# A change to a kernel

A Trainium2 kernel in Tile. Each change is traced through the code before it is run; then its result is given, and at the end why.

## The inputs

From the reference program:

~~~python
D_MODEL = 1024
BATCH = 1
SEQ = 1024
DEPTH = 1
DN_HEADS = 4
DN_HEAD_DIM = 128
DN_WIDTH = DN_HEADS * DN_HEAD_DIM
DN_CONV = 5
DN_CHUNK = 64
N_DIR = 2
SWA_Q_HEADS = 8
SWA_KV_HEADS = 2
SWA_HEAD_DIM = 64
SWA_WIDTH = SWA_Q_HEADS * SWA_HEAD_DIM
SWA_KV_WIDTH = SWA_KV_HEADS * SWA_HEAD_DIM
WINDOW = 128
BLOCK = 128
ROPE_THETA = 10000.0
EPS = 1e-6
MIX_WIDTH = DN_WIDTH + SWA_WIDTH
SPLITS = (DN_WIDTH, DN_WIDTH, DN_WIDTH, DN_WIDTH, N_DIR * DN_HEADS, N_DIR * DN_HEADS,
          SWA_WIDTH, SWA_KV_WIDTH, SWA_KV_WIDTH, SWA_WIDTH)
IN_WIDTH = 4 * DN_WIDTH + 2 * N_DIR * DN_HEADS + 2 * SWA_WIDTH + 2 * SWA_KV_WIDTH
GLA_HEADS = 4
GLA_DK = 64
GLA_DV = 128
GLA_GATE_RANK = 16
GLA_GATE_TAU = 16.0
GLA_CHUNK = 64
GLA_QK = GLA_HEADS * GLA_DK
GLA_V = GLA_HEADS * GLA_DV
ATTN_HEADS = 8
ATTN_HEAD_DIM = 64
ATTN_DIM = ATTN_HEADS * ATTN_HEAD_DIM
DILATED_PAIRS = ((128, 1), (512, 4), (2048, 16))
ATTN_BLOCK = 128
MIX_WIDTH_2 = GLA_V + ATTN_DIM
D_FF = 2816
N_MOD = 6
def setup_inputs(seed=0):
    out = dict(first_inputs(seed))
    for name, value in second_inputs(seed + 1).items():
        if name != "x":
            out[name + "_2"] = value
    return out
def setup_inputs(seed=0):
    import zlib
    import numpy as np
    out = dict(_drawn_inputs(seed))
    spreads = {}
    factors = {'norm_w': 4.099,
     'dn_out_norm_w': 6.542,
     'swa_q_norm_w': 8.0,
     'swa_k_norm_w': 8.0,
     'swa_sinks': 8.0,
     'norm1_g_2': 8.0,
     'gla_b_gate_2': 32.24,
     'gla_norm_g_2': 35.728,
     'q_norm_g_2': 33.474,
     'k_norm_g_2': 37.434,
     'norm2_g_2': 23.919,
     'conv_b_2': 26.539}
    for name, (base, spread) in spreads.items():
        noise = np.random.default_rng([zlib.crc32(name.encode()), seed]).standard_normal(out[name].shape)
        drawn = base * np.exp(spread * noise) if base else spread * noise
        out[name] = __import__('jax').numpy.asarray(drawn.astype(out[name].dtype))
    for name, factor in factors.items():
        out[name] = (out[name] * factor).astype(out[name].dtype)
    return out
~~~

## The kernel

This version passes the check below. Parts that the changes do not touch are left out, as marked.

~~~python
import re
import numpy as np
from contextlib import ExitStack
import concourse.bass as bass
import concourse.tile as tile
from concourse import mybir
from concourse._compat import with_exitstack
F32 = mybir.dt.float32
F32R = mybir.dt.float32r
BF16 = mybir.dt.bfloat16
I32 = mybir.dt.int32
U8 = mybir.dt.uint8
AF = mybir.ActivationFunctionType
ALU = mybir.AluOpType
AX = mybir.AxisListType
PSUM = bass.MemoryType.PSUM
DRAM = bass.MemoryType.DRAM
P = 128
S = 1024
H = 512
D = 1024
NK = 8
NB = 8
EPS = 1e-6
NEG = -1e30
DFF = 2816
NFF = DFF // P
BUFS_A = dict(wr=2, wh=6, wl=6, cv=4, acc=4, st=2, n1=4, n4=2, mb=1, tt=1, tmp=2)
BUFS_B = dict(qs=2, zs=2, ssb=6, pTs=3, yt=2, cmp=1, R=4, L=4, C=4, zt=2, ot=2, vn=2, S=4)
SWA_TAGS = ("qs", "zs", "ssb", "pTs", "yt")
SWA_RATE=0.6
ADA_A = 2
ADA_B = 2
NA = 48
BUFS_D = dict(vh=2, vl=1, tb=1, y=2, sp=2, qT=2, kT=2, ss=4, ph=2, pl=2, rd=1, yd=1)
BUFS_P = dict(wr=2, wh=8, wl=8, y=3, sq=1, st=2, gl=1)
BUFS_G = dict(e=4, sc=2, gv=2, gz=2, gj=1)
BUFS_F = dict(wr=2, wh=8, wl=8, u=1, xr=5)
ATT_P = 1.5
ATT_G = 1.0
G4 = [P, 4, P]
def bc(ap, n):
    return ap.unsqueeze(len(ap.shape)).to_broadcast(list(ap.shape) + [n])
def rep(ap, n):
    return ap.unsqueeze(1).to_broadcast([ap.shape[0], n] + list(ap.shape[1:]))
def run(g, n=None):
    while n is None or n > 0:
        if next(g, StopIteration) is StopIteration:
            return False
        n = n if n is None else n - 1
    return True
def merged(*gens):
    live = [iter(g) for g in gens]
    while live:
        for g in list(live):
            if not run(g, 1):
                live.remove(g)
            yield
def chained(*gens):
    for g in gens:
        yield from g
def merge(main, filler, ratio):
    due = 0.0
    for _ in main:
        due += ratio
        run(filler, int(due))
        due -= int(due)
@with_exitstack
def tile_two_blocks(ctx: ExitStack, tc: tile.TileContext, t, out, dbg=None, stop=None):
    nc = tc.nc
    dbg = dbg or {}
    V, A, G, T = nc.vector, nc.scalar, nc.gpsimd, nc.tensor
    dma = nc.sync.dma_start
    def pool(c, name, side=None, space=None):
        kw = dict(name=name, bufs=1)
        if side is not None:
            kw["side"] = side
        if space is not None:
            kw["space"] = space
        if space is not DRAM:
            kw["reuse_waits"] = "tile"
        return c.enter_context(tc.tile_pool(**kw))
# ... lines 83 to 86 left out
    def free(tag):
        if dbg or stop == "free":
            from concourse.tile import free_sbuf_bytes_per_partition as f
            print("FREE", tag, f(tc), [(p.name, p.current_size() // 128) for b, p in tc.pool_trace if b.op == "alloc" and not p._released])
    def dump(name, src):
        if name in dbg:
            dma(dbg[name], src)
    def dump_half(name, tiles):
        for h in range(2):
            if name in dbg:
                dma(dbg[name][:, h * H : (h + 1) * H], tiles[h])
    def load(pl, name, shape, src, dt=F32):
        tl = pl.tile(shape, dt, name=name, tag=name)
        dma(tl, src)
        return tl
    def scratch(name, shape):
        return dram.tile(shape, F32, name=name, tag=name)
    ident = load(cst, "ident", [P, P], t["ident"])
    ones = cst.tile([P, 1], F32, name="ones", tag="ones")
    V.memset(ones, 1.0)
    mods = cst.tile([P, 6, 8], F32, name="mods", tag="mods")
    silc = cst.tile([P, NK], F32, name="silc", tag="silc")
    def row(pl, name, n):
        return load(pl, name, [P, n], t[name].partition_broadcast(P))
    def rsqrt(dst, x, shape, tag, a=1.0, b=EPS):
        v = sm.tile(shape, F32, name=f"rv_{tag}", tag=f"rv_{tag}", bufs=2)
        ti = sm.tile(shape, I32, name=f"ri_{tag}", tag=f"ri_{tag}", bufs=2)
        u = sm.tile(shape, F32, name=f"ru_{tag}", tag=f"ru_{tag}", bufs=2)
        V.tensor_scalar(v, x, a, b, ALU.mult, ALU.add)
        V.tensor_scalar(ti, v.bitcast(I32), 1, None, ALU.logical_shift_right)
        V.tensor_scalar(dst.bitcast(I32), ti, -1.0, float(0x5F3759DF), ALU.mult, ALU.add)
        for _ in range(3):
            V.tensor_tensor(u, dst, dst, ALU.mult)
            V.scalar_tensor_tensor(u, u, -0.5, v, ALU.mult, ALU.mult)
            V.scalar_tensor_tensor(dst, u, 1.5, dst, ALU.add, ALU.mult)
        return v
    def hpage(name, dt=F32R, shape=None):
        return hp.tile(shape or [P, H], dt, name=name, tag="h", bufs=32)
    def split_to(src, name, hi=None, lo=None):
        hi = hpage(f"{name}h") if hi is None else hi
        lo = hpage(f"{name}l") if lo is None else lo
        A.activation(hi, src, AF.Copy)
        V.tensor_tensor(lo, src, hi.bitcast(F32), ALU.subtract)
        return hi, lo
    wctr = [0]
    def load_piece(page, src, shape):
        i = wctr[0]
        wctr[0] += 1
        raw, hi, lo = page("wr", f"wr{i}", shape), page("wh", f"wh{i}", shape, F32R), page("wl", f"wl{i}", shape, F32R)
        dma(raw, src)
        A.activation(hi, raw, AF.Copy)
        V.tensor_tensor(lo, raw, hi.bitcast(F32), ALU.subtract)
        return hi, lo
    def banks(c_, name, **bufs):
        pl = pool(c_, name, space=PSUM)
        return lambda tag, nm, shape=(P, H): pl.tile(list(shape), F32, name=nm, tag=tag, bufs=bufs[tag])
    def mm3(ps, ah, al, bh, bl, first, last):
        T.matmul(ps, ah, bh, start=first, stop=False)
        T.matmul(ps, ah, bl, start=False, stop=False)
        T.matmul(ps, al, bh, start=False, stop=last)
# ... lines 147 to 149 left out
            def steps(ws):
                for c in range(NB):
                    ps = pb("ps", f"{name}_{c}")
                    cols = slice((c % 4) * P, (c % 4 + 1) * P)
                    for k in range(NK):
                        hi, lo = src_[k][c // 4]
                        wh, wl = ws[k // 2]
                        mm3(ps[:, :n], hi[:, cols], lo[:, cols], wh[:, k % 2, :], wl[:, k % 2, :], k == 0, k == NK - 1)
                    evac(c, ps)
                    yield
# ... lines 160 to 162 left out
            def steps(ws):
                pss = []
                for h in range(2):
                    ps = pb("ps", f"{name}_{h}")
                    for k in range(NK):
                        wh, wl = ws[k // 4]
                        mm3(ps, wh[:, k % 4, :], wl[:, k % 4, :], src_[k][h][0], src_[k][h][1], k == 0, k == NK - 1)
                    pss.append(ps)
                    if h == 1:
                        evac(pss)
                    yield
            return loads, steps
        def project(jobs, ws):
            for i, (_, steps) in enumerate(jobs):
                nxt = [f() for f in jobs[i + 1][0]] if i + 1 < len(jobs) else None
                yield from steps(ws)
                ws = nxt
        return tm_job, fm_job, project
    def both(a, b):
        def steps(ws):
            n = len(a[0])
            s0, s1 = a[1](ws[:n]), b[1](ws[n:])
            for s_ in (s0, s1, s0, s1):
                for _ in range(4):
                    next(s_)
                    yield
            run(s0)
            run(s1)
        return a[0] + b[0], steps
    def fm_half(pp, w, hs, h, name, order=range(NK)):
        wh, wl = w
        ps = pp.tile([P, H], F32, name=name, tag="ps", bufs=8)
        for i, k in enumerate(order):
            mm3(ps, wh[:, k, :], wl[:, k, :], hs[k][h][0], hs[k][h][1], i == 0, i == NK - 1)
        return ps
    def norm_col(pb, accs, col, name):
        ps = pb(f"ssq_{name}", [P, 4])
        for c in range(4):
            for i, acc in enumerate(accs):
                T.matmul(ps[:, c : c + 1], acc[:, c * P : (c + 1) * P], ones, start=i == 0, stop=i == len(accs) - 1)
        rsqrt(col, ps, [P, 4], "n4", a=1.0 / D)
    def norm_row(pb, col, rows, name):
        ps = pb(f"rb_{name}")
        for c in range(4):
            cb = sm.tile([P, P], F32, name=f"cb_{name}{c}", tag="cb", bufs=2)
            V.tensor_copy(cb, col[:, c : c + 1].to_broadcast([P, P]))
            T.matmul(ps[:, c * P : (c + 1) * P], cb, ident, start=True, stop=True)
        A.activation(rows, ps, AF.Copy)
    def norm_half(pl, pp, acc, col, rows, name):
        pb = lambda nm, shape=(P, H): pp.tile(list(shape), F32, name=nm, tag="ps", bufs=8)
        norm_col(pb, acc, col, name)
        norm_row(pb, col, rows, name)
    def sq_sum(pl, accs, x, k, name):
        if k in (0, NK - 1):
            acc = pl.tile([P, H], F32, name=f"acc{name}{k}", tag="acc", bufs=4)
            accs.append(acc)
            A.activation(acc, x, AF.Square)
        else:
            sq = pl.tile([P, H], F32, name=f"sq_{name}{k}", tag="sq", bufs=2)
            A.activation(sq, x, AF.Square)
            G.tensor_tensor(accs[0], accs[0], sq, ALU.add)
    def out_proj(c_, wsrc, mix, resid, evac, gname, j, name, order, place):
        xp = pool(c_, f"x{name}", "right")
        wp = pool(c_, f"w{name}", "right")
        pp = pool(c_, f"pp{name}", space=PSUM)
        g = load(cst, gname, [P, NK], t[gname])
        gsc = cst.tile([P, NK], F32, name=f"gsc{name}", tag=f"gsc{name}")
        V.scalar_tensor_tensor(gsc, mods[:, j + 1, :], 1.0, g, ALU.add, ALU.mult)
        hs = [[None, None] for _ in range(NK)]
        tiles = {}
        for m in place:
            if m == "raw":
                raw0 = wp.tile([P, NK, P], F32, name=f"raw{name}0", tag="wr", bufs=2)
            else:
                tiles[m] = [wp.tile([P, NK, P], F32R, name=f"w{q}{name}{m}", tag=f"w{q}{m}") for q in "hl"]
        for h in range(2):
# ... lines 239 to 241 left out
            for m in range(NK):
                if h == 0:
                    wr = raw0 if m == 0 else wp.tile([P, NK, P], F32, name=f"raw{name}{m}", tag="wr", bufs=2)
# ... lines 245 to 248 left out
                xr = xp.tile([P, H], F32, name=f"xr{name}{h}{m}", tag="xr", bufs=12)
# ... lines 250 to 254 left out
            col = xp.tile([P, 4], F32, name=f"col{name}{h}", tag="col", bufs=2)
            rows = xp.tile([P, H], F32, name=f"rows{name}{h}", tag="rows", bufs=2)
# ... lines 257 to 265 left out
    def ada(page, pbank, js):
        for j in js:
            aac = page("aac", f"aac{j}")
            for k in range(NK):
                wa = page("wa", f"wa{j}_{k}") if k else aac
                dma(wa, t["w_ada_2"][j, k])
                A.activation(wa, wa, AF.Copy, scale=silc[:, k : k + 1])
                if k:
                    G.tensor_tensor(aac, aac, wa, ALU.add)
                yield
            ps = pbank(f"pada{j}", [P, 4])
            for i in range(4):
                T.matmul(ps[:, i : i + 1], aac[:, i * P : (i + 1) * P], ones, start=True, stop=True)
            md = mods[:, j // 2, 4 * (j % 2) : 4 * (j % 2) + 4]
            V.tensor_tensor(md, ps, md, ALU.add)
    zdram, szdram, kdram, vdram = (scratch(n, [S, 512]) for n in ("zdram", "szdram", "kdram", "vdram"))
    ydram = scratch("ydram", [512, S])
    qsdram = scratch("qsdram", [2, NB, P, 4 * P])
    mdram = scratch("mdram", [2, P * 2064])
    adram = scratch("adram", [NB, 2, P, 4 * P])
    cblk = scratch("cblk", [2, 2, P * 256])
    x1dram, x2dram = scratch("x1dram", [D, S]), scratch("x2dram", [D, S])
    mix = [[None, None] for _ in range(NK)]
    with ExitStack() as c1:
        pg = pool(c1, "pg1")
        pb = banks(c1, "ps1", ps=3, pt=3, pm=2)
        qk = [pg.tile([P, 2, S], F32, name=f"qk{h}", tag=f"qk{h}") for h in range(4)]
        def small(name, n, dt=F32):
            return pg.tile([P, NB, n], dt, name=name, tag=name)
# ... lines 295 to 299 left out
        rcol = pg.tile([P, NB], F32, name="rcol", tag="rcol")
        sv = pg.tile([P, NB, P], F32, name="sv", tag="sv")
        khh = [pg.tile([P, S], F32R, name=f"khh{g}", tag=f"khh{g}") for g in range(2)]
        klo = [pg.tile([64, S], F32R, name=f"klo{g}", tag=f"klo{g}") for g in range(2)]
        cw = pg.tile([P, 12, 5], F32, name="cw", tag="cw")
        smask = pg.tile([P, 3 * P], F32, name="smask", tag="smask")
        sinks = pg.tile([P, 8], F32, name="sinks", tag="sinks")
        tri = pg.tile([P, 4, P], F32, name="tri", tag="tri")
        trir = pg.tile([P, 2, P], F32R, name="trir", tag="trir")
        msk = pg.tile([P, 7, P], BF16, name="msk", tag="msk")
        onw = pg.tile([P, P], F32, name="onw", tag="onw")
        GT, LT, LE, GE = (tri[:, i, :] for i in range(4))
        GTr, LTr = trir[:, 0, :], trir[:, 1, :]
        groups = ([0, 7, 1, 6], [2, 5, 3, 4])
        def m_view(gi, ci):
            rows = mdram[gi].rearrange("(x r) -> x r", x=16)[4 * ci : 4 * ci + 4, : P * P]
            return rows.rearrange("h (p i) -> p h i", p=P)
        with ExitStack() as ca:
            ga = pool(ca, "ga", "right")
            rrow = ga.tile([P, S], F32, name="rrow", tag="rrow")
            def page(tag, name, shape=None, dt=F32):
                return ga.tile(shape or [P, H], dt, name=name, tag=tag, bufs=BUFS_A[tag])
# ... lines 322 to 325 left out
            def tables():
                for nm, scale in (("k", 1.0), ("q", 0.125)):
                    wr = page("st", f"nw{nm}", [P, P])
                    dma(wr, t[f"swa_{nm}_norm_w"].partition_broadcast(P))
                    for i in range(2):
                        tb = page("cv", f"tab{nm}{i}", [P, NB, 64])
                        dma(tb, t["rope"][:, i])
                        if scale == 1.0:
                            G.tensor_tensor(tb, tb, rep(wr[:, i * 64 : (i + 1) * 64], NB), ALU.mult)
                        else:
                            if i == 0:
                                A.activation(wr, wr, AF.Copy, scale=scale)
                            G.tensor_tensor(tb, tb, rep(wr[:, i * 64 : (i + 1) * 64], NB), ALU.mult)
                        tabs[nm, i] = tb
            def sums(y, n, Hn, ss, name):
                sq = page("acc", f"sq{name}", [P, n, Hn, 64])
                G.tensor_tensor(sq, y, y, ALU.mult)
                V.tensor_reduce(ss, sq, AX.X, ALU.add)
            def rotated(y, rr, n, Hn, c, nm, name):
                V.tensor_tensor(y, y, bc(rr, 64), ALU.mult)
                t1, t2 = page("acc", f"t1{name}", [P, n, Hn, 64]), page("acc", f"t2{name}", [P, n, Hn, 64])
                for i in range(n):
# ... lines 348 to 363 left out
            def kv_evac(c, ps):
                if c == 0:
                    norm_col(pbt, xacc[0], rcol[:, 0:4], "a0")
                    ys["ss"] = sm.tile([P, NB, 2], F32, name="ssk2", tag="ss2")
# ... lines 368 to 372 left out
                if c % 4 == 0:
                    ys[c // 4] = pg.tile([P, 4, 2, 64], F32, name=f"ky{c}", tag="wa", bufs=2)
# ... lines 375 to 378 left out
                if c == 7:
                    tables()
                    rr = sm.tile([P, NB, 2], F32, name="rrk2", tag="rr2")
# ... lines 382 to 391 left out
            def q_evac(g):
                def f(c, ps):
                    if c == 0:
                        ys["ss"] = sm.tile([P, NB, 4], F32, name=f"ssq{g}", tag="ss4", bufs=2)
# ... lines 396 to 401 left out
                    if c == 7:
                        rr = sm.tile([P, NB, 4], F32, name=f"rrq{g}", tag="rr4", bufs=2)
# ... lines 404 to 413 left out
            def evac_z(dst, g, nm):
                def f(c, ps):
                    zt = page("st", f"{nm}{g}_{c}", [P, 256])
                    A.activation(zt, ps[:, :256], AF.Silu, scale=rcol[:, c : c + 1])
                    dma(dst[c * P : (c + 1) * P, g * 256 : (g + 1) * 256], zt)
                return f
            def evac_dn(m):
                kind, hd = m // 4, m % 4
                def f(pss):
                    raw = [page("cv", f"raw{m}{h}", [P, H + 4]) for h in range(2)]
                    G.memset(raw[0][:, 0:2], 0.0)
# ... lines 425 to 553 left out
            def chunks(gi):
                for ci in range(4):
                    yield from m_chunk(gi, ci)
# ... lines 557 to 597 left out
            for i, f in enumerate(jobs[0][0]):
                for k in (2 * i, 2 * i + 1):
                    x_tile(0, k)
                ws0.append(f())
            for k in range(NK):
                x_tile(1, k)
# ... lines 604 to 607 left out
            ad = ada(
                lambda tag, nm: pg.tile([P, H], F32, name=nm, tag=tag, bufs=dict(aac=1, wa=2)[tag]), lambda nm, shape: pb("pm", nm, shape), range(4)
# ... lines 610 to 623 left out
        with ExitStack() as cb_:
            gb = pool(cb_, "gb", "right")
            gs = pool(cb_, "gs", "right")
            def page(tag, name, shape=None, dt=F32):
                return (gs if tag in SWA_TAGS else gb).tile(shape or G4, dt, name=name, tag=tag, bufs=BUFS_B[tag])
            def tiny(name, shape, bufs=3):
                return sm.tile(shape, F32, name=name, tag=re.sub(r"\d+", "", name), bufs=bufs)
            prog = [0]
            def swa():
                for b in range(NB):
                    for g in range(2):
                        kb0, kb1 = max(b - 1, 0), min(b + 2, NB)
                        n = (kb1 - kb0) * P
                        ks = slice(kb0 * P, kb1 * P)
                        mo = (kb0 - b + 1) * P
                        gs = slice(4 * g, 4 * g + 4)
                        nm_ = f"{b}{g}"
                        qst = page("qs", f"qs{nm_}", G4, F32R)
                        dma(qst.bitcast(F32), qsdram[g, b].rearrange("p (h d) -> p h d", h=4))
                        zt = page("zs", f"zs{nm_}", [P, 4, 64])
                        dma(zt, szdram[b * P : (b + 1) * P, g * 256 : (g + 1) * 256].rearrange("p (h d) -> p h d", h=4))
                        mx, den = tiny(f"wmx{nm_}", [P, 4]), tiny(f"wden{nm_}", [P, 4])
                        sts = []
                        for h in range(4):
                            pss = pb("pt", f"pss{nm_}{h}")
                            T.matmul(pss[:, :n], qst[:, h, :], khh[g][:, ks], start=True, stop=False)
                            T.matmul(pss[:, :n], qst[0:64, h, :], klo[g][:, ks], start=False, stop=True)
                            s_ = page("ssb", f"ssb{nm_}{h}", [P, 3 * P])
                            V.tensor_tensor_reduce(
                                out=s_[:, :n], in0=pss[:, :n], in1=smask[:, mo : mo + n], scale=1.0, scalar=NEG,
                                op0=ALU.add, op1=ALU.max, accum_out=mx[:, h : h + 1],
                            )
                            sts.append(s_)
                            yield
                        nm = tiny(f"wnm{nm_}", [P, 4])
                        V.tensor_tensor(mx, mx, sinks[:, gs], ALU.max)
                        V.tensor_scalar(nm, mx, -1.0, None, ALU.mult)
                        for h in range(4):
                            A.activation(sts[h][:, :n], sts[h][:, :n], AF.Exp, bias=nm[:, h : h + 1], accum_out=den[:, h : h + 1])
                        es = tiny(f"wes{nm_}", [P, 4])
                        V.tensor_tensor(es, sinks[:, gs], mx, ALU.subtract)
                        A.activation(es, es, AF.Exp)
                        V.tensor_tensor(den, den, es, ALU.add)
                        V.reciprocal(den, den)
                        G.tensor_tensor(zt, zt, bc(den, 64), ALU.mult)
                        yield
                        po = pb("pt", f"po{nm_}", [P, 4, 64])
                        pts = []
                        for i, kb in enumerate(range(kb0, kb1)):
                            pt = pb("pt", f"pT{nm_}{kb}", G4)
                            for h in range(4):
                                T.transpose(pt[:, h, :], sts[h][:, i * P : (i + 1) * P], ident)
                            pT = page("pTs", f"pTs{nm_}{kb}")
                            if kb % 2 == 0:
                                A.activation(pT, pt, AF.Copy)
                            else:
                                V.tensor_copy(pT, pt)
                            pts.append(pT)
                            yield
                        for h in range(4):
                            for i, kb in enumerate(range(kb0, kb1)):
                                T.matmul(po[:, h, :], pts[i][:, h, :], sv[:, kb, g * 64 : (g + 1) * 64], start=i == 0, stop=kb == kb1 - 1)
                        V.tensor_tensor(zt, zt, po, ALU.mult)
                        yield
                        pt = pb("pt", f"yp{nm_}", [P, 2, P])
                        for i in range(2):
                            T.transpose(pt[:, i, :], zt[:, 2 * i : 2 * i + 2, :].rearrange("p a b -> p (a b)"), ident)
                        yt = page("yt", f"yt{nm_}", [P, 2, P])
                        A.activation(yt, pt, AF.Copy)
                        dma(ydram[g * 256 : (g + 1) * 256, b * P : (b + 1) * P].rearrange("(i p) s -> p i s", p=P), yt)
                        prog[0] += 1
                        yield
            tw, odt = {}, {}
            def t_stage(gi):
                cs = groups[gi]
                cmp_ = page("cmp", f"cmp{gi}", [P, 2, 4, 64])
                for u in range(2):
                    dma(cmp_[:, u].rearrange("p a (h c) -> p (a h) c", c=16), cblk[gi, u].rearrange("(x p c) -> p x c", x=16, c=16))
                C, R, L, M = {}, {}, {}, {}
                for ci, c in enumerate(cs):
                    M[c] = hpage(f"M{c}", F32, G4)
                    dma(M[c], m_view(gi, ci))
                for ci, c in enumerate(cs):
                    def exp_(u, mk, dst, eng):
                        src = cmp_[:, u, ci, :].rearrange("p (h c) -> p h c", h=4).unsqueeze(2).to_broadcast([P, 4, 8, 16])
                        eng.tensor_tensor(
                            dst.rearrange("p h (n c) -> p h n c", c=16), src, rep(msk[:, mk, :].rearrange("p (n c) -> p n c", c=16), 4), ALU.mult
                        )
                        return dst
                    R[c] = exp_(0, 1, page("R", f"r4{c}"), V)
                    L[c] = exp_(1, 1, page("L", f"l4{c}"), V)
                    C[c] = exp_(0, 0, page("C", f"c4{c}"), G)
                yield
                for l in range(4, 7):
                    pr = {}
                    for c in cs:
                        b_ = page("zt", f"b{l}{c}")
                        G.tensor_tensor(b_, M[c], rep(msk[:, l - 2, :], 4), ALU.mult)
                        pp_ = pb("ps", f"pp{l}{c}", G4)
                        for h in range(4):
                            T.matmul(pp_[:, h, :], b_[:, h, :], R[c][:, h, :], start=True, stop=True)
                        pr[c] = page("ot", f"p{l}{c}")
                        A.activation(pr[c], pp_, AF.Copy)
                        yield
                    for c in cs:
                        px = pb("ps", f"px{l}{c}", G4)
                        for h in range(4):
                            T.matmul(px[:, h, :], L[c][:, h, :], pr[c][:, h, :], start=True, stop=True)
                        V.tensor_tensor(C[c], C[c], px, ALU.subtract)
                        yield
                    for c in cs:
                        pct = pb("ps", f"pc{l + 1}{c}", G4)
                        for h in range(4):
                            T.transpose(pct[:, h, :], C[c][:, h, :], ident)
                        if l < 6:
                            L[c] = page("L", f"l{l + 1}{c}")
                            V.tensor_tensor(L[c], pct, rep(msk[:, l + 1, :], 4), ALU.mult)
                            R[c] = page("R", f"r{l + 1}{c}")
                            G.tensor_tensor(R[c], C[c], rep(msk[:, l + 1, :], 4), ALU.mult)
                        else:
                            for d, mat in enumerate((LE, GE)):
                                tw[c, d] = hpage(f"tw{c}{d}", F32, G4)
                                V.tensor_tensor(tw[c, d], pct, rep(mat, 4), ALU.mult)
                        yield
            def scan(d, step, st):
                c = step if d == 0 else 7 - step
                cols = slice(c * P, (c + 1) * P)
                nm_ = f"{c}{d}"
                kt, vt, aT = page("R", f"kt{nm_}"), page("L", f"vt{nm_}"), page("C", f"aT{nm_}")
                dma(kt, kdram[cols, :].rearrange("p (h d) -> p h d", h=4))
                dma(vt, vdram[cols, :].rearrange("p (h d) -> p h d", h=4))
                dma(aT, adram[c, d].rearrange("p (h d) -> p h d", h=4))
                G.tensor_tensor(kt, kt, bc(edec[:, c, 4 * d : 4 * d + 4], P), ALU.mult)
                if st is not None:
                    pk = pb("ps", f"pk{nm_}", G4)
                    for h in range(4):
                        T.matmul(pk[:, h, :], qk[h][:, 0, cols], st[:, h, :], start=True, stop=True)
# ... lines 761 to 803 left out
                yield None
            def finish(cs):
                sso, ro = tiny(f"sso{cs[0]}", [P, 2, 4]), tiny(f"ro{cs[0]}", [P, 2, 4])
                zts = []
# ... lines 808 to 849 left out
            def swa_mix(f):
                for k in range(4):
                    yt = page("zt", f"ys{k}{f}", [P, H])
                    dma(yt, ydram[k * P : (k + 1) * P, f * H : (f + 1) * H])
                    mix[4 + k][f] = split_to(yt, f"my{k}{f}")
# ... lines 855 to 867 left out
        def evac1(xr, ps, m, cols):
            V.tensor_tensor(xr, ps, xr, ALU.add)
            dma(x1dram[m * P : (m + 1) * P, cols], xr)
# ... lines 871 to 879 left out
    with ExitStack() as c2:
        dp = pool(c2, "dp", "right")
        pg = pool(c2, "pg2", "right")
        pb = banks(c2, "ps2", ps=3, pa=2, pt=2, po=1)
        gq = [pg.tile([P, S], F32, name=f"gq{i}", tag=f"gq{i}") for i in range(2)]
        gk = [pg.tile([P, S], F32, name=f"gk{i}", tag=f"gk{i}") for i in range(2)]
        glrT = pg.tile([16, S], F32, name="glrT", tag="glrT")
# ... lines 887 to 891 left out
        def page(tag, name, shape, dt=F32):
            return dp.tile(shape, dt, name=name, tag=tag, bufs=BUFS_D[tag])
        kl = dp.tile([P, S], F32R, name="kl", tag="kl")
# ... lines 895 to 924 left out
        def attend(h, ready):
            qT, kT, tb, vv = ready
            hi_ = slice(64 * (h % 2), 64 * (h % 2) + 64)
            for j in range(NB // 2):
                ss = []
                den = dp.tile([P, 2], F32, name=f"ade{h}{j}", tag="ade", bufs=2)
                for b in (2 * j, 2 * j + 1):
# ... lines 932 to 935 left out
                    mx = dp.tile([P, 2], F32, name=f"amx{h}{b}", tag="amx", bufs=4)
# ... lines 937 to 954 left out
                for g0 in range(0, 2 * j + 2, 2):
# ... lines 956 to 962 left out
                    V.tensor_tensor(pl[:, :n], pt[:, :n], ph[:, :n].bitcast(F32), ALU.subtract)
                    def pv(g, x, start=False, stop=False):
                        a = 2 * P * (g - g0)
                        n1 = P if g == 2 * j + 1 else 2 * P
                        T.matmul(po[:, 2 * P - n1 : 2 * P], vv[:, g], x[:, a : a + n1], start=start, stop=stop)
# ... lines 968 to 979 left out
        def heads(h0, h1):
            ready = {h0: prep(h0)}
            for h in range(h0, h1):
                if h + 1 < h1:
                    ready[h + 1] = prep(h + 1)
                yield from attend(h, ready.pop(h))
                yield
        def load_mixa(i):
            for f in range(2):
                hi, lo = hpage(f"ma{i}{f}h"), hpage(f"ma{i}{f}l")
                dma(lo.bitcast(F32), yadram[i * P : (i + 1) * P, f * H : (f + 1) * H])
                A.activation(hi, lo.bitcast(F32), AF.Copy)
                V.tensor_tensor(lo, lo.bitcast(F32), hi.bitcast(F32), ALU.subtract)
                mixa[i][f] = (hi, lo)
        with ExitStack() as ca:
            ga = pool(ca, "ga2")
            def page2(tag, name, shape=None, dt=F32):
                return ga.tile(shape or [P, H], dt, name=name, tag=tag, bufs=BUFS_P[tag])
            tm_job, fm_job, project = projections(page2, pb, hs)
            ys = {}
            def a_evac(dst, g, nm):
                def f(c, ps):
                    if c % 4 == 0:
                        ys[nm, g, "ss"] = sm.tile([P, 4, 4], F32, name=f"ass{nm}{g}{c}", tag="ss4", bufs=2)
# ... lines 1004 to 1011 left out
                    if c % 4 == 3:
                        rr = sm.tile([P, 4, 4], F32, name=f"arr{nm}{g}{c}", tag="rr4", bufs=2)
# ... lines 1014 to 1024 left out
            def store(dst, g, nm, func=AF.Copy):
                def f(c, ps):
                    zt = page2("st", f"{nm}{g}_{c}", [P, 256])
                    if func is AF.Copy and c % 2:
                        V.tensor_copy(zt, ps[:, :256])
                    else:
                        A.activation(zt, ps[:, :256], func)
                    dma(dst[c * P : (c + 1) * P, g * 256 : (g + 1) * 256], zt)
                return f
            def gv_glr(c, ps):
                store(gvdram, 0, "gv")(c, ps)
                gl = page2("gl", f"gl{c}", [P, 16])
                V.tensor_copy(gl, ps[:, 256:272])
                pt = pb("pt", f"glp{c}", [16, P])
                T.transpose(pt, gl, ident)
                V.tensor_copy(glrT[:, c * P : (c + 1) * P], pt)
            def fm_evac(m):
                def f(pss):
                    for h in range(2):
                        A.activation((gq + gk)[m][:, h * H : (h + 1) * H], pss[h], AF.Copy, scale=0.125 if m < 2 else 1.0)
                return f
# ... lines 1046 to 1062 left out
        with ExitStack() as cg:
            gp = pool(cg, "gp")
            def page3(tag, name, shape=None, dt=F32):
                return gp.tile(shape or [P, H], dt, name=name, tag=tag, bufs=BUFS_G[tag])
            gmask = gp.tile([P, 7, P], U8, name="gmask", tag="gmask")
# ... lines 1068 to 1075 left out
            sel = gp.tile([P, 2], F32, name="sel", tag="sel")
# ... lines 1077 to 1079 left out
            qb = [[gp.tile([P, 4, 2, 64], F32, name=f"qb{i}{m}", tag=f"qb{i}{m}") for m in range(2)] for i in range(2)]
            for q_ in qb[0] + qb[1]:
                G.memset(q_, 0.0)
            def own(h):
                ps = pb("ps", f"pd{h}", [P, 4, 2, 2])
                for m in range(2):
                    pr = page3("e", f"qk{m}{h}")
                    G.tensor_tensor(pr, gq[m][:, h * H : (h + 1) * H], gk[m][:, h * H : (h + 1) * H], ALU.mult)
                    for c in range(4):
                        T.matmul(ps[:, c, m, :], pr[:, c * P : (c + 1) * P], sel, start=True, stop=True)
                dg = pg.tile([P, 16], F32, name=f"dg{h}", tag="dg", bufs=2)
                A.activation(dg, ps.rearrange("p c m e -> p (c m e)"), AF.Copy)
                V.tensor_tensor(sc[h].rearrange("p c m e i -> p (c m e) i"), rep(ident, 16), bc(dg, P), ALU.mult)
            def scores(h, q_, k_, lev):
                b = 1 << lev
                odd = lambda x: x.rearrange("p (n t b) -> p n t b", t=2, b=b)[:, :, 1, :]
                for c2 in range(2):
                    ps = pb("ps", f"ps{lev}{h}{c2}", [P, 2, 2, 2, 64])
                    for c in range(2):
                        cc = 2 * c2 + c
                        for m in range(2):
                            T.matmul(ps[:, c, m], k_[m][:, cc * P : (cc + 1) * P], q_[m][:, cc], start=True, stop=True)
                    d_ = sc[h][:, 2 * c2 : 2 * c2 + 2].rearrange("p c m e (n t b) -> p (c m e) n t b", t=2, b=b)[:, :, :, 1, :]
                    V.copy_predicated(d_, rep(odd(gmask[:, lev, :]), 8), ps.rearrange("p c m e (n b) -> p (c m e) n b", b=b))
            def gla():
# ... lines 1105 to 1152 left out
                egl2 = pg.tile([P, 2, NB], F32, name="egl2", tag="egl2")
# ... lines 1154 to 1170 left out
                Sbd = [gp.tile([P, 2, 2, P], F32, name=f"Sbd{i}", tag=f"Sbd{i}") for i in range(2)]
                for i in range(2):
                    G.memset(Sbd[i], 0.0)
                for c in range(NB):
# ... lines 1175 to 1204 left out
                    sso, ro = (pg.tile([P, 4], F32, name=f"{n_}{c}", tag=n_, bufs=2) for n_ in ("gss", "gro"))
# ... lines 1206 to 1234 left out
        def evac2(xr, ps, m, cols):
            V.scalar_tensor_tensor(xr, ps, mods[:, 2, m : m + 1], xr, ALU.mult, ALU.add)
            dma(x2dram[m * P : (m + 1) * P, cols], xr)
# ... lines 1238 to 1241 left out
    with ExitStack() as cf:
        fw = pool(cf, "fw")
        ap_ = pool(cf, "act", "right")
        act = [ap_.tile([P, S], F32, name=f"act{j}", tag=f"act{j}") for j in range(NFF)]
        fcw = load(ap_, "fcw", [P, 2 * NFF, 3], t["conv_w_2"])
        fcb = load(ap_, "fcb", [P, 2 * NFF], t["conv_b_2"])
        def page4(tag, name, shape, dt=F32):
            return fw.tile(shape, dt, name=name, tag=tag, bufs=BUFS_F[tag])
        with ExitStack() as cu:
            pp = pool(cu, "ppu", space=PSUM)
            nxt = {}
            def up_w(m):
                nxt[m] = [load_piece(page4, t["w_up_2"][m][:, 4 * i : 4 * i + 4, :], [P, 4, P]) for i in range(2)]
            ad = ada(lambda tag, nm: page4("xr", nm, [P, H]), lambda nm, shape: pp.tile(shape, F32, name=nm, tag="ps", bufs=4), range(10, 12))
# ... lines 1256 to 1258 left out
            for i, m in enumerate(ms):
                j = i // 2
                ws = nxt.pop(m)
                ps = pp.tile([P, S], F32, name=f"up{m}", tag="ps", bufs=4)
# ... lines 1263 to 1279 left out
        with ExitStack() as cw_:
            pp = pool(cw_, "ppw", space=PSUM)
            for g in range(2):
                ps = [[pp.tile([P, H], F32, name=f"dn{g}{m}{h}", tag=f"dn{m}{h}", bufs=1) for h in range(2)] for m in range(4)]
# ... lines 1284 to 1305 left out
    same = lambda l: (r >> l) == (c >> l)
# ... lines 1307 to 1317 left out
    smask = np.where(np.abs(kk - r) <= P, 0.0, NEG).astype(f)
# ... lines 1319 to 1370 left out
def kernel(**inputs):
# ... lines 1372 to 1375 left out
    for name, a in _layout(inputs).items():
        arrays[f"in_{name}"] = a
        aps[name] = nc.dram_tensor(f"in_{name}", a.shape, mybir.dt.from_np(a.dtype), kind="ExternalInput").ap()
    out = nc.dram_tensor("out_t", (D, S), F32, kind="ExternalOutput").ap()
# ... lines 1380 to 1384 left out
~~~

## The check

Each version is built for the chip and then run in the instruction-level simulator with its race detector on. The run must end, and the outputs must be finite and agree with the reference within bounds. A version can fail by a data race, a semaphore race, a deadlock, NaN or inf, wrong values, a read of memory that it has not written, or a refusal by the build. The simulator fills memory that was never written with NaN and refuses most reads of bytes that still belong to an earlier tile. Tile gives a tile its slot at its first write; tiles of one tag take their slots in the order in which the code first writes them, while other ready work may be reordered; a deadlock over slots is found when the kernel is built.

## Change 1, to the kernel above

~~~diff
--- before.py
+++ after.py
@@ -26,9 +26,10 @@
 DFF = 2816
 NFF = DFF // P
 BUFS_A = dict(wr=2, wh=6, wl=6, cv=4, acc=4, st=2, n1=4, n4=2, mb=1, tt=1, tmp=2)
-BUFS_B = dict(qs=2, zs=2, ssb=6, pTs=3, yt=2, cmp=1, R=4, L=4, C=4, zt=2, ot=2, vn=2, S=4)
-SWA_TAGS = ("qs", "zs", "ssb", "pTs", "yt")
-SWA_RATE=0.6
+BUFS_B = dict(qs=2, zs=2, ssb=8, pTs=3, cmp=1, R=4, L=4, C=4, zt=2, ot=2, vn=2, S=4)
+SWA_TAGS = ("qs", "zs", "ssb", "pTs")
+SWA_RATE=0.9
+PS_B = dict(ps=2, pm=1, pq=2, pt=2, po=1)
 ADA_A = 2
 ADA_B = 2
 NA = 48
@@ -288,7 +289,6 @@
     mix = [[None, None] for _ in range(NK)]
     with ExitStack() as c1:
         pg = pool(c1, "pg1")
-        pb = banks(c1, "ps1", ps=3, pt=3, pm=2)
         qk = [pg.tile([P, 2, S], F32, name=f"qk{h}", tag=f"qk{h}") for h in range(4)]
         def small(name, n, dt=F32):
             return pg.tile([P, NB, n], dt, name=name, tag=name)
@@ -316,6 +316,7 @@
             return rows.rearrange("h (p i) -> p h i", p=P)
         with ExitStack() as ca:
             ga = pool(ca, "ga", "right")
+            pb = banks(ca, "ps1", ps=3, pt=3, pm=2)
             rrow = ga.tile([P, S], F32, name="rrow", tag="rrow")
             def page(tag, name, shape=None, dt=F32):
                 return ga.tile(shape or [P, H], dt, name=name, tag=tag, bufs=BUFS_A[tag])
@@ -624,75 +625,85 @@
         with ExitStack() as cb_:
             gb = pool(cb_, "gb", "right")
             gs = pool(cb_, "gs", "right")
+            pb = banks(cb_, "psb", **PS_B)
             def page(tag, name, shape=None, dt=F32):
                 return (gs if tag in SWA_TAGS else gb).tile(shape or G4, dt, name=name, tag=tag, bufs=BUFS_B[tag])
             def tiny(name, shape, bufs=3):
                 return sm.tile(shape, F32, name=name, tag=re.sub(r"\d+", "", name), bufs=bufs)
-            prog = [0]
+            def swa_scores(b, g):
+                kb0, kb1 = max(b - 1, 0), min(b + 2, NB)
+                n = (kb1 - kb0) * P
+                ks = slice(kb0 * P, kb1 * P)
+                mo = (kb0 - b + 1) * P
+                gs = slice(4 * g, 4 * g + 4)
+                nm_ = f"{b}{g}"
+                qst = page("qs", f"qs{nm_}", G4, F32R)
+                dma(qst.bitcast(F32), qsdram[g, b].rearrange("p (h d) -> p h d", h=4))
+                zt = page("zs", f"zs{nm_}", [P, 4, 64])
+                dma(zt, szdram[b * P : (b + 1) * P, g * 256 : (g + 1) * 256].rearrange("p (h d) -> p h d", h=4))
+                mx, den = tiny(f"wmx{nm_}", [P, 4]), tiny(f"wden{nm_}", [P, 4])
+                sts = []
+                for h in range(4):
+                    pss = pb("pq", f"pss{nm_}{h}")
+                    T.matmul(pss[:, :n], qst[:, h, :], khh[g][:, ks], start=True, stop=False)
+                    T.matmul(pss[:, :n], qst[0:64, h, :], klo[g][:, ks], start=False, stop=True)
+                    s_ = page("ssb", f"ssb{nm_}{h}", [P, 3 * P])
+                    V.tensor_tensor_reduce(
+                        out=s_[:, :n], in0=pss[:, :n], in1=smask[:, mo : mo + n], scale=1.0, scalar=NEG,
+                        op0=ALU.add, op1=ALU.max, accum_out=mx[:, h : h + 1],
+                    )
+                    sts.append(s_)
+                    yield
+                nm = tiny(f"wnm{nm_}", [P, 4])
+                V.tensor_tensor(mx, mx, sinks[:, gs], ALU.max)
+                V.tensor_scalar(nm, mx, -1.0, None, ALU.mult)
+                for h in range(4):
+                    A.activation(sts[h][:, :n], sts[h][:, :n], AF.Exp, bias=nm[:, h : h + 1], accum_out=den[:, h : h + 1])
+                es = tiny(f"wes{nm_}", [P, 4])
+                V.tensor_tensor(es, sinks[:, gs], mx, ALU.subtract)
+                A.activation(es, es, AF.Exp)
+                V.tensor_tensor(den, den, es, ALU.add)
+                V.reciprocal(den, den)
+                G.tensor_tensor(zt, zt, bc(den, 64), ALU.mult)
+                yield sts, zt
+            def swa_values(b, g, sts, zt):
+                kb0, kb1 = max(b - 1, 0), min(b + 2, NB)
+                nm_ = f"{b}{g}"
+                pts = []
+                for i, kb in enumerate(range(kb0, kb1)):
+                    pt = pb("pt", f"pT{nm_}{kb}", G4)
+                    for h in range(4):
+                        T.transpose(pt[:, h, :], sts[h][:, i * P : (i + 1) * P], ident)
+                    pT = page("pTs", f"pTs{nm_}{kb}")
+                    if kb % 2 == 0:
+                        A.activation(pT, pt, AF.Copy)
+                    else:
+                        V.tensor_copy(pT, pt)
+                    pts.append(pT)
+                    yield
+                po = pb("po", f"po{nm_}", [P, 4, 64])
+                for h in range(4):
+                    for i, kb in enumerate(range(kb0, kb1)):
+                        T.matmul(po[:, h, :], pts[i][:, h, :], sv[:, kb, g * 64 : (g + 1) * 64], start=i == 0, stop=kb == kb1 - 1)
+                V.tensor_tensor(zt, zt, po, ALU.mult)
+                yield
+                pt = pb("pt", f"yp{nm_}", [P, 2, P])
+                for i in range(2):
+                    T.transpose(pt[:, i, :], zt[:, 2 * i : 2 * i + 2, :].rearrange("p a b -> p (a b)"), ident)
+                yt = pg.tile([P, 2, P], F32, name=f"yt{nm_}", tag="wa", bufs=2)
+                A.activation(yt, pt, AF.Copy)
+                dma(ydram[g * 256 : (g + 1) * 256, b * P : (b + 1) * P].rearrange("(i p) s -> p i s", p=P), yt)
+                yield
             def swa():
+                last = None
                 for b in range(NB):
                     for g in range(2):
-                        kb0, kb1 = max(b - 1, 0), min(b + 2, NB)
-                        n = (kb1 - kb0) * P
-                        ks = slice(kb0 * P, kb1 * P)
-                        mo = (kb0 - b + 1) * P
-                        gs = slice(4 * g, 4 * g + 4)
-                        nm_ = f"{b}{g}"
-                        qst = page("qs", f"qs{nm_}", G4, F32R)
-                        dma(qst.bitcast(F32), qsdram[g, b].rearrange("p (h d) -> p h d", h=4))
-                        zt = page("zs", f"zs{nm_}", [P, 4, 64])
-                        dma(zt, szdram[b * P : (b + 1) * P, g * 256 : (g + 1) * 256].rearrange("p (h d) -> p h d", h=4))
-                        mx, den = tiny(f"wmx{nm_}", [P, 4]), tiny(f"wden{nm_}", [P, 4])
-                        sts = []
-                        for h in range(4):
-                            pss = pb("pt", f"pss{nm_}{h}")
-                            T.matmul(pss[:, :n], qst[:, h, :], khh[g][:, ks], start=True, stop=False)
-                            T.matmul(pss[:, :n], qst[0:64, h, :], klo[g][:, ks], start=False, stop=True)
-                            s_ = page("ssb", f"ssb{nm_}{h}", [P, 3 * P])
-                            V.tensor_tensor_reduce(
-                                out=s_[:, :n], in0=pss[:, :n], in1=smask[:, mo : mo + n], scale=1.0, scalar=NEG,
-                                op0=ALU.add, op1=ALU.max, accum_out=mx[:, h : h + 1],
-                            )
-                            sts.append(s_)
+                        for r in swa_scores(b, g):
                             yield
-                        nm = tiny(f"wnm{nm_}", [P, 4])
-                        V.tensor_tensor(mx, mx, sinks[:, gs], ALU.max)
-                        V.tensor_scalar(nm, mx, -1.0, None, ALU.mult)
-                        for h in range(4):
-                            A.activation(sts[h][:, :n], sts[h][:, :n], AF.Exp, bias=nm[:, h : h + 1], accum_out=den[:, h : h + 1])
-                        es = tiny(f"wes{nm_}", [P, 4])
-                        V.tensor_tensor(es, sinks[:, gs], mx, ALU.subtract)
-                        A.activation(es, es, AF.Exp)
-                        V.tensor_tensor(den, den, es, ALU.add)
-                        V.reciprocal(den, den)
-                        G.tensor_tensor(zt, zt, bc(den, 64), ALU.mult)
-                        yield
-                        po = pb("pt", f"po{nm_}", [P, 4, 64])
-                        pts = []
-                        for i, kb in enumerate(range(kb0, kb1)):
-                            pt = pb("pt", f"pT{nm_}{kb}", G4)
-                            for h in range(4):
-                                T.transpose(pt[:, h, :], sts[h][:, i * P : (i + 1) * P], ident)
-                            pT = page("pTs", f"pTs{nm_}{kb}")
-                            if kb % 2 == 0:
-                                A.activation(pT, pt, AF.Copy)
-                            else:
-                                V.tensor_copy(pT, pt)
-                            pts.append(pT)
-                            yield
-                        for h in range(4):
-                            for i, kb in enumerate(range(kb0, kb1)):
-                                T.matmul(po[:, h, :], pts[i][:, h, :], sv[:, kb, g * 64 : (g + 1) * 64], start=i == 0, stop=kb == kb1 - 1)
-                        V.tensor_tensor(zt, zt, po, ALU.mult)
-                        yield
-                        pt = pb("pt", f"yp{nm_}", [P, 2, P])
-                        for i in range(2):
-                            T.transpose(pt[:, i, :], zt[:, 2 * i : 2 * i + 2, :].rearrange("p a b -> p (a b)"), ident)
-                        yt = page("yt", f"yt{nm_}", [P, 2, P])
-                        A.activation(yt, pt, AF.Copy)
-                        dma(ydram[g * 256 : (g + 1) * 256, b * P : (b + 1) * P].rearrange("(i p) s -> p i s", p=P), yt)
-                        prog[0] += 1
-                        yield
+                        if last:
+                            yield from swa_values(*last)
+                        last = (b, g, *r)
+                yield from swa_values(*last)
             tw, odt = {}, {}
             def t_stage(gi):
                 cs = groups[gi]
@@ -716,21 +727,24 @@
                 yield
                 for l in range(4, 7):
                     pr = {}
-                    for c in cs:
-                        b_ = page("zt", f"b{l}{c}")
-                        G.tensor_tensor(b_, M[c], rep(msk[:, l - 2, :], 4), ALU.mult)
-                        pp_ = pb("ps", f"pp{l}{c}", G4)
-                        for h in range(4):
-                            T.matmul(pp_[:, h, :], b_[:, h, :], R[c][:, h, :], start=True, stop=True)
-                        pr[c] = page("ot", f"p{l}{c}")
-                        A.activation(pr[c], pp_, AF.Copy)
-                        yield
-                    for c in cs:
-                        px = pb("ps", f"px{l}{c}", G4)
-                        for h in range(4):
-                            T.matmul(px[:, h, :], L[c][:, h, :], pr[c][:, h, :], start=True, stop=True)
-                        V.tensor_tensor(C[c], C[c], px, ALU.subtract)
-                        yield
+                    for i in range(5):
+                        if i < 4:
+                            c = cs[i]
+                            b_ = page("zt", f"b{l}{c}")
+                            G.tensor_tensor(b_, M[c], rep(msk[:, l - 2, :], 4), ALU.mult)
+                            pp_ = pb("ps", f"pp{l}{c}", G4)
+                            for h in range(4):
+                                T.matmul(pp_[:, h, :], b_[:, h, :], R[c][:, h, :], start=True, stop=True)
+                            pr[c] = page("ot", f"p{l}{c}")
+                            A.activation(pr[c], pp_, AF.Copy)
+                            yield
+                        if i > 0:
+                            c = cs[i - 1]
+                            px = pb("ps", f"px{l}{c}", G4)
+                            for h in range(4):
+                                T.matmul(px[:, h, :], L[c][:, h, :], pr[c][:, h, :], start=True, stop=True)
+                            V.tensor_tensor(C[c], C[c], px, ALU.subtract)
+                            yield
                     for c in cs:
                         pct = pb("ps", f"pc{l + 1}{c}", G4)
                         for h in range(4):
~~~

### Trace

1. Hunks in order.
- Constants: `ssb` goes from 6 to 8 slots, tag `yt` is dropped, `SWA_RATE` becomes 0.9, and `PS_B = dict(ps=2, pm=1, pq=2, pt=2, po=1)` is new.
- The PSUM pool `ps1` leaves scope `c1`.
- `ps1` is opened in scope `ca` with the same tags.
- Scope `cb_` gets the PSUM pool `psb`. `prog` is removed. `swa` splits into `swa_scores` and `swa_values`, skewed by one block. `pss` moves to `pq`, `po` to tag `po`, `yt` to tag `wa` of `pg`.
- `t_stage`: the `pp_` and `px` loops are interleaved over `range(5)`, touching `zt`, `ot`, `ps`.

2. PSUM space. Does `psb` fit? The slot count is 2+1+2+2+1 = 8. `pss` is [128,512] fp32, 2048 bytes per partition. G4 is 4·128·4 = 2048 bytes. `po` is 4·64·4 = 1024 bytes, padded to a bank. The Trainium skill, "PSUM — Partial Sum Buffer", gives 8 banks of 2 KiB per partition. `ps1` (3+3+2 = 8) is released at the end of `ca`, before `psb` opens, so 8 of 8 banks suffice. `psb` closes with `cb_`, whereas the old `ps1` lived to the end of `c1`; `out_proj` opens its own PSUM pool and finds the banks free.

3. The name `pb`. Closures defined in `ca` look `pb` up late, so a generator such as `ad` that continued into `cb_` would draw on `psb`, which still holds `ps`, `pt` and `pm`. The lines driving the generators, and the rest of `scan` and `finish`, are left out, so their demand on `ps=2` and `pm=1` is not visible.

4. SBUF space. Per partition, `ssb` grows by 2·384·4 = 3072 bytes and `yt` frees 2·(2·128·4) = 2048 bytes, a net 1024 bytes in `gs`. The new `yt` of 1024 bytes goes into `wa`, whose slots are already [P,H] fp32, 2048 bytes, with the same `bufs=2` that `kv_evac` and `ad` pass. `pg` does not grow. The total cannot be formed from the printed lines.

5. The name `prog`. `prog = [0]` and `prog[0] += 1` both go. No printed line reads `prog`; the only two printed uses are the ones removed.

6. The value `r`. `for r in swa_scores(b, g): yield` sees four `None` values, then `yield sts, zt`. After the loop `r` is `(sts, zt)`, so `last = (b, g, *r)` has four items and matches `swa_values(b, g, sts, zt)`. The order is S(0,0), S(0,1), V(0,0), S(1,0), V(0,1), …, S(7,1), V(7,0), and the trailing `yield from swa_values(*last)` gives V(7,1). All 16 blocks are stored once. `kb0, kb1` are recomputed from the passed `b`: (0,2) for b=0, (2,5) for b=3, (6,8) for b=7.

7. Slots of `ssb`. Does the skew need more than 8? Number the blocks k=0..15. S0 takes four slots, S1 the other four. V0 transposes all four `sts` of S0. S2 then needs S0's slots, whose last readers are the transposes of V0, placed before S2. In the middle, S9 reuses the slots of S7, read by V7, which follows S8 and precedes S9. S15 reuses S13's. Two blocks are live at most, 2·4 = 8, exactly the new count.

8. Slots of `zs` and `qs`. `zt` of block k is written by the DMA in Sk and last read by `T.transpose(pt[:, i, :], zt[...])` in Vk. At S(k+2) the tiles k and k+1 hold the two slots, and k's readers all precede S(k+2). The DMA for block k+2 may stall the sync queue until Vk's transposes finish; those depend on no later DMA. `qst` is read only by the matmuls of its own Sk. `wmx`, `wden`, `wnm`, `wes` (tags with digits stripped, 3 slots) are all last read inside `swa_scores`, `den` by `G.tensor_tensor(zt, zt, bc(den, 64), ALU.mult)`. No cycle forms.

9. PSUM tags in `swa`. `pq` has two slots: h=0 and h=1 take them, h=2 reuses h=0's after its `tensor_tensor_reduce`, which comes earlier in the code. `pt` has two: for b=3, `pT` tiles kb=2,3,4 are each copied out before the following `yield`, so kb=4 reuses the slot of kb=2. `pTs=3` holds the three copies until the `po` matmuls; the next V reuses them afterwards. `yp` takes a `pt` slot freed by the copies and is read before the `yield`. `po` has one slot, written and read by `V.tensor_tensor(zt, zt, po, ALU.mult)` with no `yield` between, so the next `po` finds it released.

10. Accumulation in `po`. Four groups share one bank. The same PSUM page states that a start matmul clears the written-bits of the whole bank but not the data. The loop is h outer, kb inner, so group h ends before group h+1 starts, and matmuls complete in program order on TensorE. The finished columns keep their data. In `pss`, the second matmul (`start=False`, K=64) writes the same 128 partitions and n ≤ 384 columns that the first set, and so accumulates.

11. `yt` under tag `wa`. Written whole by `A.activation(yt, pt, AF.Copy)` before the DMA reads it, with no `yield` between. The earlier `wa` users are `ky0`, `ky4` and the `wa` pages of `ada`; each `ada` page is read by the add before its `yield`, and the `ky` tiles belong to the projection stage. `pg` is open for all of `c1`. ScalarE reading PSUM and writing SBUF is legal, and the new tile waits on the release of the slot's earlier holder.

12. `t_stage` by hand, for `cs = [0,7,1,6]`. i=0: `pp` 0, `pr[0]`. i=1: `pp` 7, `pr[7]`, then `px` 0. i=2: `pp` 1, `pr[1]` takes the `ot` slot of `pr[0]`, last read by `px` 0 at i=1; then `px` 7. i=3: `pr[6]` reuses `pr[7]`; `px` 1. i=4: `px` 6. Two `pr` are live at most.

13. A count to resolve: the old order wrote four `pr` before any `px` with `ot=2`. That held because other ready work may be reordered: `pp` 0, 7, 1 filled `ps=3`, `pp` 6 reused the first, and `px` 0 reused the slot of `pp` 7, both already copied. With `ps=2` the old order would put `px` 0 behind `pp` 1, stuck on `ot`. In the new order each `pp_` and `px` is consumed before its `yield` and each needed release lies earlier in the code. The data is unchanged: `pp_` reads `b_` and `R[c]`, `px` reads `L[c]` and `pr[c]`, and `R`, `L` are rewritten only in the `pct` loop after i=4. Each `pct` is read before its `yield` too.

14. Rate. `ydram` is a DRAM pool tile, so `swa_mix` reads are ordered after writes traced before them. The yield count per block is still 5 + (2 or 3) + 2, and 0.9 advances `swa` faster than 0.6, only with a lag of one block. The driver lines are left out.

15. Weighing. No printed line gives a fault: banks total 8, every tag's peak equals or stays under its slots, and the arithmetic is the same. The riskiest new access is V(k) reading `sts` and `zt` after S(k+1), closed by `ssb=8` and `zs=2`; next is `pr[c]` under `ps=2`, closed by `c = cs[i - 1]`. The residual risk lies in unseen uses of `ps`, `pm` or `prog` and in the extra 1024 bytes. The forecast is a pass.

Verdict before the run: it passes the check (chance of passing: 66 in 100).

### Result

The version passed the check.

## Why change 1 passed

A near version deadlocked:

~~~text
DeadlockException: Deadlock detected!
Tile p41_4631 (needed by I-4632, InstActivation from kernel.py::737) is waiting for a slot of tag 'ot' of pool 'gb' (bufs=2); all of that tag's slots are held by p40_4597, p47_4617.
Tile px40_4652 (needed by I-4653, InstMatmult from kernel.py::742) is waiting for a slot of tag 'ps' of pool 'psb' (bufs=2); all of that tag's slots are held by pp41_4626, pp46_4640.
Tile b51_4806 (needed by I-4807, InstTensorTensor from kernel.py::732) is waiting for a slot of tag 'zt' of pool 'gb' (bufs=2); all of that tag's slots are held by b50_4771, b57_4787.
[cut]
~~~

From that version to this one:

~~~diff
--- before.py
+++ after.py
@@ -728,19 +728,22 @@
                 for l in range(4, 7):
                     pr = {}
-                    for c in cs:
-                        b_ = page("zt", f"b{l}{c}")
-                        G.tensor_tensor(b_, M[c], rep(msk[:, l - 2, :], 4), ALU.mult)
-                        pp_ = pb("ps", f"pp{l}{c}", G4)
-                        for h in range(4):
-                            T.matmul(pp_[:, h, :], b_[:, h, :], R[c][:, h, :], start=True, stop=True)
-                        pr[c] = page("ot", f"p{l}{c}")
-                        A.activation(pr[c], pp_, AF.Copy)
-                        yield
-                    for c in cs:
-                        px = pb("ps", f"px{l}{c}", G4)
-                        for h in range(4):
-                            T.matmul(px[:, h, :], L[c][:, h, :], pr[c][:, h, :], start=True, stop=True)
-                        V.tensor_tensor(C[c], C[c], px, ALU.subtract)
-                        yield
+                    for i in range(5):
+                        if i < 4:
+                            c = cs[i]
+                            b_ = page("zt", f"b{l}{c}")
+                            G.tensor_tensor(b_, M[c], rep(msk[:, l - 2, :], 4), ALU.mult)
+                            pp_ = pb("ps", f"pp{l}{c}", G4)
+                            for h in range(4):
+                                T.matmul(pp_[:, h, :], b_[:, h, :], R[c][:, h, :], start=True, stop=True)
+                            pr[c] = page("ot", f"p{l}{c}")
+                            A.activation(pr[c], pp_, AF.Copy)
+                            yield
+                        if i > 0:
+                            c = cs[i - 1]
+                            px = pb("ps", f"px{l}{c}", G4)
+                            for h in range(4):
+                                T.matmul(px[:, h, :], L[c][:, h, :], pr[c][:, h, :], start=True, stop=True)
+                            V.tensor_tensor(C[c], C[c], px, ALU.subtract)
+                            yield
                     for c in cs:
                         pct = pb("ps", f"pc{l + 1}{c}", G4)
~~~

The change cuts `ps` from 3 banks to 2 (`PS_B = dict(ps=2, ...)`) while `ot` stays at 2, and `t_stage` is where that could most easily break. The rule is Tile's slot order: tiles of one tag are first written in code order. The cycle is printed in the message.

In the near version all four `pp_` of a level precede any `px`. For `cs = [0, 7, 1, 6]`, `p40` and `p47` hold both `ot` slots. `p41` waits for one, and the first, `p40`, is released only by `px40`. `px40` waits for `ps`, held by `pp41` and `pp46`; `pp41` is released only by the copy into `p41`. The `b51` line likely follows from this, since the next level's `R[c]` needs the stalled `C[c]`. The build finds the deadlock, so no program reaches a chip.

The original kernel has the same two loops; `ps=3` protected them by leaving a third bank for `px40` beside `pp41` and `pp46`.

The passing version closes it with `c = cs[i - 1]`. The `ps` order becomes pp0, pp7, px0, pp1, px7, pp6, px1, px6. `px40` reads `pr[0]` at i=1, before `pr[1]` needs that slot at i=2, so at most two `pr` are live. The pass is a simulator result; a chip was not run.

The trace in hindsight. Steps 12 and 13 decided it: they ran the interleaved order and predicted the stall of the old order at `ps=2`. One detail in step 13 is true but incomplete, as it names only one of the two holders: "`px` 0 behind `pp` 1". `px40` is the fifth `ps` tile, behind both `pp41` and `pp46`, which hold the two slots in the message. Steps 3, 4, 5, 11 and 14 rested on left-out lines: the use of `ps=2` and `pm=1` in `scan` and `finish`, the SBUF total, readers of `prog`, the last readers of `ky`, and the drivers. The pass settles those doubts for this check, including the net 1024 bytes.

To carry over. When a change lowers the slot count of a PSUM tag, list that tag's tiles in code order through every loop that shares it. Check that no tile waiting for a slot is itself needed to release a second tag, such as the SBUF copies of those banks, while the reader that would free its own slot waits for that second tag.
